# A change to a kernel

A Trainium2 kernel in raw Bass. Each change is traced through the code before it is run; then its result is given, and at the end why.

## The inputs

From the reference program:

~~~python
D_MODEL = 2048
BATCH = 1
SEQ = 128
DEPTH = 1
DEC_BATCH = 1
DEC_SEQ = 256
PAST_LEN = 128
GRID_W = 64
D_MIX = D_MODEL
GLA_WIDTH = D_MIX // 2
GLA_HEADS = 4
GLA_DV = GLA_WIDTH // GLA_HEADS
GLA_DK = GLA_DV // 2
GLA_KDIM = GLA_HEADS * GLA_DK
GLA_RANK = 16
GLA_TAU = 16.0
GLA_CHUNK = 64
HY_WIDTH = D_MIX - GLA_WIDTH
HY_ORDER = 2
HY_SHORT = 3
HY_BANDS = 16
HY_PE_DIM = 1 + 2 * HY_BANDS
HY_FILTER_HIDDEN = 64
HY_TARGET = 1e-2
HY_FAST_PCT = 0.3
HY_SLOW_PCT = 1.5
N_GROUPS = 4
EXP_PER_GROUP = 4
N_EXPERTS = N_GROUPS * EXP_PER_GROUP
TOP_K_IN_GROUP = 2
D_EXPERT = D_MODEL // 4
N_IN_COLS = 2 * GLA_KDIM + 2 * GLA_WIDTH + 2 * GLA_RANK + (HY_ORDER + 1) * HY_WIDTH
EPS = 1e-6
kernel_name = 'hybrid_gla_hyena_hmoe_diffusion_step'
~~~

The reference program's inputs, by name, type and shape:

~~~text
x_prompt: float32 [1, 128, 2048]
x_sample: float32 [1, 256, 2048]
c: float32 [1, 2048]
state_gla_fwd: float32 [1, 1, 4, 128, 256]
state_gla_bwd: float32 [1, 1, 4, 128, 256]
c_ctx: float32 [2048]
w_ada: float32 [1, 2048, 12288]
b_ada: float32 [1, 12288]
g_pre_mix: float32 [1, 2048]
g_post_mix: float32 [1, 2048]
g_pre_ffn: float32 [1, 2048]
g_post_ffn: float32 [1, 2048]
w_in: float32 [1, 2048, 6176]
w_dec_f: float32 [1, 16, 512]
b_dec_f: float32 [1, 512]
w_dec_b: float32 [1, 16, 512]
b_dec_b: float32 [1, 512]
g_gla: float32 [1, 256]
hy_conv_w: float32 [1, 3, 3072]
hy_conv_b: float32 [1, 3072]
hy_w1: float32 [1, 33, 64]
hy_b1: float32 [1, 64]
hy_w2: float32 [1, 64, 64]
hy_b2: float32 [1, 64]
hy_w3: float32 [1, 64, 4096]
hy_freq: float32 [1, 64]
hy_bias: float32 [1, 2, 1024]
g_hy: float32 [1, 1024]
w_out: float32 [1, 2048, 2048]
w_router_grp: float32 [1, 2048, 4]
b_router_grp: float32 [1, 4]
w_router_exp: float32 [1, 2048, 16]
b_router_exp: float32 [1, 16]
w_exp_gate: float32 [1, 16, 2048, 512]
w_exp_up: float32 [1, 16, 2048, 512]
w_exp_down: float32 [1, 16, 512, 2048]
~~~

## The kernel

This version passes the check below. Parts that the changes do not touch are left out, as marked.

~~~python
import math
from contextlib import ExitStack
import numpy as np
import concourse.bass as bass
from concourse import mybir
F32 = mybir.dt.float32
I32 = mybir.dt.int32
ALU = mybir.AluOpType
ACT = mybir.ActivationFunctionType
AX = mybir.AxisListType
P = 128
D = 2048
KT = D // P
SEQ, DEC = 128, 256
NT = (SEQ + DEC) // P
TOK = NT * P
# ... lines 17 to 21 left out
HYW = 1024
HALF = HYW // 2
BANDS, HID = 16, 64
PE_DIM = 1 + 2 * BANDS
# ... lines 26 to 29 left out
NCOL = 512
COL_Q, COL_K, COL_V, COL_G = 0, 512, 1024, 2048
COL_LR, COL_HY = 3072, 3104
SLOT = 4096
RING = 3
BLK = 64
# ... lines 36 to 42 left out
TILES = [[0], [1, 2]]
# ... lines 44 to 49 stand in the diff
    sel = np.zeros((P, 2, P), np.float32)
# ... lines 51 to 63 left out
    same = (i[:, None] // CHUNK) == (i[None, :] // CHUNK)
# ... lines 65 to 67 left out
    even, odd = np.outer(i, w), np.outer(i + 0.5, w)
    ahead = [np.cos(even), np.sin(even), np.cos(odd), np.sin(odd)]
    back = [m.T / n for m, n in zip(ahead[:2] + ahead, (P, P, 2 * P, 2 * P, 2 * P, 2 * P))]
    dft = np.stack(ahead + back, 1)
    pe, decay = np.zeros((PE_DIM, TOK), np.float32), np.zeros((P, NT, HYW), np.float32)
    bands = np.linspace(1e-4, BANDS - 1, BANDS, dtype=np.float32).astype(np.float64)
    rate = np.abs(np.linspace(math.log(1e-2) / 1.5, math.log(1e-2) / 0.3, HYW, dtype=np.float32))
    for tiles in TILES:
# ... lines 76 to 87 left out
    def op(self, ins, sem=None):
        sem = self.step if sem is None else sem
        ins.then_inc(sem, 1)
        self.n[sem.name] = self.n.get(sem.name, 0) + 1
        self.last = (sem, self.n[sem.name])
    def sync(self):
        self.e.wait_ge(*self.last)
ARENA = 26624
MIX = 6144
AT_ARENA = RING * SLOT
AT_HT = AT_ARENA + ARENA
AT_MOD = AT_HT + KT * TOK
# ... lines 100 to 103 left out
def build(nc, T):
    ctx = ExitStack()
    with ctx:
        def sb(name, shape, dt=F32):
            return ctx.enter_context(nc.sbuf_tensor("s_" + name, shape, dt))
        sems = {}
        def S(name):
            if name not in sems:
                sems[name] = ctx.enter_context(nc.semaphore(name))
            return sems[name]
# ... lines 114 to 116 left out
        hT = mem[:, AT_HT:AT_MOD].rearrange("p (k t) -> p k t", k=KT)
# ... lines 118 to 121 left out
        ones = sb("ones", [P, P])
# ... lines 123 to 126 left out
        colB = sb("colB", [P, 96])
        hdn = sb("hdn", [P, TOK])
        stat = sb("stat", [P, 64])
# ... lines 130 to 135 left out
        ident, tri = base[:, 0:P], base[:, P:2 * P]
        sel = base[:, 2 * P:4 * P].rearrange("p (c m) -> p c m", c=2)
# ... lines 138 to 144 left out
        ps = ctx.enter_context(nc.psum_tensor("ps", [P, 8, NCOL], F32))
        def region(start, *shape, rows=P):
            n = int(np.prod(shape))
            assert start + n <= ARENA, (start, n)
            v = arena[0:rows, start:start + n]
            if len(shape) == 1:
                return v
            names = "abcde"[:len(shape)]
            sizes = dict(zip(names, shape))
            return v.rearrange(f"p ({' '.join(names)}) -> p {' '.join(names)}", **sizes)
        x_sb = region(2 * MIX, NT, D)
        y_sb = region(3 * MIX, NT, D)
        h_tm = region(0, NT, D)
        w1s = region(24576, HID, rows=PE_DIM)
        w2s = region(24640, 2 * HID, rows=HID)
        pe_sb = region(24768, TOK, rows=PE_DIM)
        ftmp = region(23552, 2, TOK)
        rowsA = region(25856, P, rows=50)
        rowsB = region(25984, P, rows=96)
        reset = region(26112, TOK)
        one_col = region(26496, 2, 32)
        wlr = region(21504, KT, 2 * RANK)
# ... lines 167 to 172 stand in the diff
        Pb = [region(MIX + 3072 * d, HEADS, TOK) for d in range(2)]
        Bb = [region(MIX + 1536 + 3072 * d, HEADS, TOK) for d in range(2)]
        ksT = [region(2 * MIX + 1536 * d, NT, HEADS * DK) for d in range(2)]
        vtm = region(2 * MIX + 3072, NT, HEADS * DV)
        gtm = region(3 * MIX, NT, HEADS * DV)
# ... lines 178 to 194 stand in the diff
            return v.rearrange(f"p ({' '.join(names)}) -> p {' '.join(names)}", **dict(zip(names, shape)))
        wr = at(AT_GAIN, KT, 32)
# ... lines 197 to 233 left out
        h_dram = nc.dram_tensor("h_rows", [TOK, D], F32).ap()
# ... lines 235 to 240 stand in the diff
        def nth_read(reader, key):
            names = used[uses[key][0]]
            return sum(reader in uses[k][1] for k in names[:uses[key][2]])
        def wait_read(eng, reader, key):
            eng.wait_ge(S(f"free_{reader}{uses[key][0]}"), nth_read(reader, key))
        def take(pe, bank, key, readers=("dve",)):
            assert key not in uses, key
            if used[bank]:
                for r in uses[used[bank][-1]][1]:
                    wait_read(pe, r, used[bank][-1])
            uses[key] = (bank, readers, len(used[bank]) + 1)
            used[bank].append(key)
        def filled(key):
            return S(f"full{uses[key][0]}")
        def read(eng, key):
            bank, _, nth = uses[key]
            eng.wait_ge(S(f"full{bank}"), nth)
            return bank
        def freed(reader, key):
            return S(f"free_{reader}{uses[key][0]}")
# ... lines 261 to 270 left out
        def slot_done(ins, key=None):
# ... lines 272 to 295 left out
        def piece_src(n):
            q, a, b = chunk_place(n // PIECES)
            rows = n % PIECES * 2 * P
            cols = q * D + 2 * a * NCOL
# ... lines 300 to 315 left out
        def _(pe):
            mm, tr = nc.tensor.matmul, nc.tensor.transpose
            pe.wait_ge(S("in_base"), 16)
# ... lines 319 to 330 stand in the diff
                take(pe, bank, key)
                pe.wait_ge(S("chunk_ready"), m + 1)
                for c in range(2):
                    for j in range(2):
                        r = 32 * (2 * a + j)
                        mi = mm(ps[r:r + 32, bank, b * 256:(b + 1) * 256], one_col[:, c, :],
                                chunk_sums(m)[:, c, j * 256:(j + 1) * 256], start=(c == 0), stop=(c == 1),
                                skip_group_check=True)
                mi.then_inc(filled(key), 1)
            ada_at = [0]
            def ada_step():
# ... lines 342 to 344 left out
                for n in range(8):
# ... lines 346 to 351 left out
                    if k == KT - 1 and n == 3:
                        m.then_inc(filled(key), 1)
                slot_done(m, key if k == KT - 1 else None)
# ... lines 355 to 373 stand in the diff
                    m = tr(ps[:, bank, m_ * P:(m_ + 1) * P], mod[:, q, m_ * P:(m_ + 1) * P], ident)
                m.then_inc(filled(f"modT{q}"), 1)
# ... lines 376 to 379 left out
            def project_half(key, kind, w, col0, kh, readers=("act",), between=None, banks=(0, 1, 2, 3),
                             head=iter(()), turn=iter(())):
                n = 4 if kind == "fm" else NT
                v = next_slot(pe, w_block(w, kh * 8 * P, col0))
                for m_ in range(n):
                    bk = f"{key}_{m_}"
                    if kh == 0:
                        take(pe, banks[m_], bk, readers)
                    if m_ == 2 and between:
                        between()
                    for k in range(8):
                        kk = kh * 8 + k
                        if key == "q" and m_ == 0:
                            pe.wait_ge(S("h_modulated"), kk + 1)
                        if kind == "fm":
                            m = mm(ps[:, banks[m_], 0:TOK], v[:, k, m_ * P:(m_ + 1) * P], hT[:, kk, :],
                                   start=(kk == 0), stop=(kk == KT - 1))
                        else:
                            m = mm(ps[:, banks[m_], :], hT[:, kk, m_ * P:(m_ + 1) * P], v[:, k, :],
                                   start=(kk == 0), stop=(kk == KT - 1))
                        if k == 7 and (m_ < n - 1 or kh == 0):
                            if kh == 1:
                                m.then_inc(filled(bk), 1)
                            if m_ == n - 1:
                                slot_done(m)
                        elif k == 7:
                            slot_done(m, bk)
                        if (m_ * 8 + k + 1) % n == 0:
                            next(head, None)
                    next(turn, None)
                if (key, kh) in ADA_SUMS:
                    ada_sum(ADA_SUMS[key, kh])
# ... lines 412 to 459 left out
            def gla_output(h, t):
# ... lines 461 to 470 left out
                for d, c in inter:
                    r = CHUNK * (c % 2)
                    m = mm(ps[r:r + CHUNK, o, 0:DV], Pb[d][:, h, c * CHUNK:(c + 1) * CHUNK],
                           Sst[:, d, STATE_IN[d][c], :], start=False, stop=(d, c) == inter[-1],
                           skip_group_check=True)
                m.then_inc(filled(f"o{h}{t}"), 1)
# ... lines 477 to 485 left out
            def hy_turn(hb, part, banks=(2, 3, 2), chunk=None):
                for t in range(NT):
                    if t == 0:
                        wait_read(pe, "dve", f"hy{hb}{part}_3")
# ... lines 490 to 494 left out
                    m.then_inc(filled(key), 1)
                    if t == NT - 1 and chunk is not None:
                        ada_sum(chunk)
                    yield
# ... lines 499 to 530 stand in the diff
                    wait_read(pe, "act", f"zx{ho // 2}0{NT - 1}")
                for t, table, row, bank in ((0, COS, 0, 3), (0, SIN, 1, 2), (1, COS, 2, 4), (2, COS_ODD, 3, 7),
                                            (1, SIN, 4, 5), (2, SIN_ODD, 5, 6)):
                    transform(zx[:, 0, t, :], table, f"Z{ho}{row}", bank, ("act",) if t == 2 else ("dve",))
            def conv_back(ho):
                for t in range(NT):
                    pe.wait_ge(S("Y_ready"), 6 * ho + 2 * t + 2)
# ... lines 538 to 541 left out
                    m.then_inc(filled(f"c{ho}{t}"), 1)
            project_half("g1", "tm", w_in, COL_G + NCOL, 0)
            project_half("g1", "tm", w_in, COL_G + NCOL, 1, head=gla_head(0))
            for hb, part, ho in HYENA_BLOCKS:
                where = (f"hy{hb}{part}", "fm", w_in, COL_HY + part * HYW + hb * HALF)
                both = ("act", "dve")
# ... lines 548 to 557 left out
                if ho == 0:
                    project_half(*where, 0, both, turn=hy_turn(0, 1, (7, 7, 7), 11))
                else:
# ... lines 561 to 569 stand in the diff
            def turn_y(g, banks):
                pe.wait_ge(*((S("ygla_ready"), NT * HEADS), (S("yhy_ready"), NT))[g])
                for kt in range(8):
# ... lines 573 to 579 left out
                    m.then_inc(filled(f"yT{g}{kt}"), 1)
# ... lines 581 to 681 left out
            pe.sem_inc(S("x_turns"), 1)
# ... lines 683 to 793 left out
        def _(sp):
# ... lines 795 to 843 left out
            for t in range(NT):
                if t == NT - 1:
                    sp.wait_ge(filled("h223"), uses["h223"][2])
                    load_weights(1, 2)
                wait_read(sp, "act", f"h2{t}3")
                sp.dma_start(h_dram[t * P:(t + 1) * P, :], h_tm[:, t, :]).then_inc(S("h_stored"), 16)
# ... lines 850 to 865 left out
            for half in range(2):
                c = slice(half * (D // 2), (half + 1) * (D // 2))
                sp.wait_ge(S("out_ready"), half + 3)
# ... lines 869 to 871 left out
        def _(pool):
            g = Engine(pool, S("pool_step"))
# ... lines 874 to 880 stand in the diff
            for c in range(2):
# ... lines 882 to 890 left out
            for i, name in enumerate(("g_pre_mix", "g_post_mix", "g_pre_ffn", "g_post_ffn")):
# ... lines 892 to 897 stand in the diff
            pool.wait_ge(S("wdec_zero"), 1)
            for j in range(4):
# ... lines 900 to 913 stand in the diff
                else:
                    wait_read(pool, "dve", f"o{h - 1}2")
                for d, name in enumerate(("state_gla_fwd", "state_gla_bwd")):
                    pool.dma_start(Sst[:, d, 2, :], T[name][0, 0, h]).then_inc(S("in_s0"), 16)
                wait_read(pool, "dve", f"upd{h}11")
                for d, name in enumerate(("new_fwd", "new_bwd")):
                    pool.dma_start(T[name][0, 0, h], Sst[:, d, 1, :]).then_inc(S("state_out"), 16)
            for i in range(3):
                rows = slice((NE - 1) * BLK + i * DEC, (NE - 1) * BLK + (i + 1) * DEC)
                pool.dma_start(y_dram[rows, :], T["x_sample"][0]).then_inc(S("y_filled"), 16)
            pool.wait_ge(S("in_base"), 16)
            pool.dma_start(y_dram[Y_ROWS:Y_ROWS + 1, :].rearrange("o (r n) -> (o r) n", r=8), base[2:10, 2 * P:4 * P]
# ... lines 926 to 944 stand in the diff
                               ).then_inc(S("gate_rows"), 16)
            wait_read(pool, "dve", "c32")
            for t in range(NT):
                pool.dma_start(x_sb[:, t, :], x_rows[t]).then_inc(S("in_x_again"), 16)
# ... lines 949 to 961 left out
            pool.dma_start(br[:, 0:NG], T["b_router_grp"].broadcast_to([P, NG])).then_inc(S("in_router"), 16)
            pool.dma_start(br[:, NG:NG + NE], T["b_router_exp"].broadcast_to([P, NE])).then_inc(S("in_router"), 16)
# ... lines 964 to 967 left out
            def fetch(b):
                pool.wait_ge(S("x_turns"), b * 2 + 1)
# ... lines 970 to 1002 left out
        def _(act):
            a = Engine(act, S("act_step"))
# ... lines 1005 to 1018 stand in the diff
            act.wait_ge(S("sT_zero"), 1)
            for c in range(2):
                a.op(A(sT[:, :, c], colA[:, 16 * c:16 * c + 16], ACT.Silu), S("sT_ready"))
            act.wait_ge(S("sin_arg"), 1)
            a.op(A(ftmp[0:HID, 1, :], ftmp[0:HID, 0, :], ACT.Sin), S("hid_ready"))
            def squares(src, junk, col):
                a.sync()
                a.op(A(junk, src, ACT.Square, accum_out=stat[:, col:col + 1]))
            def roots(col, n, width):
# ... lines 1028 to 1049 stand in the diff
            for d in range(2):
                for h in range(HEADS):
# ... lines 1052 to 1113 left out
                conv_middle(0, 1, m_)
# ... lines 1115 to 1136 stand in the diff
                    key = f"yT{g}{kt}"
                    b = read(act, key)
# ... lines 1139 to 1146 left out
            def h_columns2(t, groups=(0, 2)):
                for g in groups:
                    b = read(act, f"h2T{t}{g}")
                    for i in range(4):
                        kt = 4 * g + i
# ... lines 1152 to 1251 left out
            for n, t in enumerate(ORDER):
                for half in range(2):
                    act.wait_ge(S("rows_up"), 2 * n + half + 1)
# ... lines 1255 to 1264 left out
        def _(dve):
# ... lines 1266 to 1268 left out
            def inverse_roots(col, n):
                rms_n[0] += 1
                dve.wait_ge(S("rms"), rms_n[0])
                v.op(ve.reciprocal(stat[:, col:col + n], stat[:, col:col + n]))
                v.sync()
# ... lines 1274 to 1281 stand in the diff
                v.op(ve.tensor_scalar(u, ps[0:n_rows, b, 0:TOK], fcol[0:n_rows, bcol:bcol + 1], fcol[0:n_rows, 2:3],
                                      ALU.add, ALU.mult),
                     freed("dve", key))
                v.sync()
                v.op(ve.tensor_scalar(n, u, 1 / (2 * math.pi), MAGIC, ALU.mult, ALU.add))
                v.sync()
                v.op(ve.tensor_scalar(n, n, MAGIC, None, ALU.subtract))
                v.sync()
                v.op(ve.scalar_tensor_tensor(out=u, in0=n, scalar=-TWO_PI_HI, in1=u, op0=ALU.mult, op1=ALU.add))
                v.sync()
                v.op(ve.scalar_tensor_tensor(out=u, in0=n, scalar=-TWO_PI_LO, in1=u, op0=ALU.mult, op1=ALU.add))
                v.sync()
                v.op(ve.tensor_scalar(u, u, PI_SAFE, -PI_SAFE, ALU.min, ALU.max), S("sin_arg"))
            dve.wait_ge(S("in_mlp"), 16 * 9)
            sine_argument("hid1", 0, HID)
            def mod_chunk(m):
# ... lines 1298 to 1301 left out
                r, cols = slice(64 * a, 64 * a + 64), slice(256 * h, 256 * h + 256)
# ... lines 1303 to 1318 left out
            def ada_steps():
                for m in range(CHUNKS):
# ... lines 1321 to 1324 left out
                    for i in range(PIECES):
                        n = PIECES * m + i
                        dve.wait_ge(S(f"piece{n % 4}"), 32 * (n // 4 + 1))
                        for k in range(2):
# ... lines 1329 to 1338 left out
                            if i == PIECES - 1 and k == 1:
                                v.sync()
                                dve.sem_inc(S("chunk_ready"), 1)
                            yield
            ada = ada_steps()
# ... lines 1344 to 1353 stand in the diff
                b = read(dve, f"modT{q}")
# ... lines 1355 to 1360 left out
            wait_read(dve, "act", f"xT{KT - 1}")
            for kt in range(KT):
                for c, toks in ((0, slice(0, SEQ)), (1, slice(SEQ, TOK))):
                    v.op(ve.tensor_scalar(hT[:, kt, toks], hT[:, kt, toks], modT[:, 1, c, kt:kt + 1],
# ... lines 1365 to 1370 stand in the diff
                    wait_read(dve, "act", f"la{d}{h}")
# ... lines 1372 to 1374 left out
            dve.wait_ge(S("pool_const"), 1)
# ... lines 1376 to 1440 left out
            def meanwhile(h, event):
                if h == 2:
                    run(1)
                    if event % 2 == 1:
                        short_conv(0, 0, event // 2)
                else:
                    run((2, 1, 2, 1, 1, 1, 2, 2)[event])
# ... lines 1448 to 1456 left out
            def short_conv(hb, part, m_):
# ... lines 1458 to 1463 left out
                for tap, w in ((0, colB[:, c:c + 1]), (2, colB[:, 48 + c:49 + c])):
# ... lines 1465 to 1468 left out
                    v.op(ve.scalar_tensor_tensor(out=yw[:, :, to(CHUNK)], in0=uw[:, :, fr(CHUNK)], scalar=w,
                                                 in1=yw[:, :, to(CHUNK)], op0=ALU.mult, op1=ALU.add),
# ... lines 1471 to 1523 stand in the diff
                v.op(ve.tensor_tensor(Yb[:, 0, :], Yb[:, 0, :], temps[0], ALU.subtract), S("Y_ready"))
                v.op(ve.tensor_tensor(Yb[:, 1, :], Yb[:, 1, :], temps[1], ALU.add), S("Y_ready"))
# ... lines 1526 to 1532 left out
                products(Yb[:, 2, :], Yb[:, 3, :], 2, temps[0], temps[2], (temps[1], temps[3]))
# ... lines 1534 to 1540 stand in the diff
                for i, (plus, minus) in enumerate(((temps[0], temps[4]), (temps[2], temps[1]))):
                    v.op(ve.tensor_tensor(Yb[:, 2 + i, :], plus, minus, ALU.add), S("Y_ready"))
                for i, (plus, minus) in enumerate(((temps[0], temps[4]), (temps[2], temps[1]))):
                    v.op(ve.tensor_tensor(Yb[:, 4 + i, :], plus, minus, ALU.subtract), S("Y_ready"))
            def gate_conv(ho):
                if ho == 1:
                    dve.wait_ge(S("state_out"), 32 * HEADS)
                for t in range(NT):
                    b = read(dve, f"c{ho}{t}")
                    dst = zx[:, 0, t, :] if ho % 2 == 0 else z2[:, t, ho // 2, :]
# ... lines 1551 to 1576 left out
            for hb, part, ho in HYENA_BLOCKS[2:]:
                if ho > 0:
                    long_conv(ho - 1)
# ... lines 1580 to 1589 stand in the diff
            inverse_roots(20, NT)
# ... lines 1591 to 1595 left out
            def h_columns2(t, groups=(1, 3)):
                for g in groups:
                    b = read(dve, f"h2T{t}{g}")
                    for i in range(4):
                        kt = 4 * g + i
# ... lines 1601 to 1816 left out
    T = {name: nc.dram_tensor("in_" + name, a.shape, mybir.dt.from_np(a.dtype), kind="ExternalInput").ap()
         for name, a in arrays.items()}
    for name, shape in _OUTS:
        T[name] = nc.dram_tensor("out_" + name, shape, F32, kind="ExternalOutput").ap()
# ... lines 1821 to 1823 left out
~~~

## The check

Each version is built for the chip and then run in the instruction-level simulator with its race detector on. The run must end, and the outputs must be finite and agree with the reference within bounds. A version can fail by a data race, a semaphore race, a deadlock, NaN or inf, wrong values, a read of memory that it has not written, or a refusal by the build. The simulator fills memory that was never written with NaN and refuses most reads of bytes that still belong to an earlier tile.

## Change 1, to the kernel above

~~~diff
--- before.py
+++ after.py
@@ -44,6 +44,8 @@
 NROW = 6
 COS, SIN, COS_ODD, SIN_ODD, BACK = 0, 1, 2, 3, 4
 NTAB = 10
+N_FILT = 4
+SPECTRUM_AT = (1, 3, 5, 0, 4, 2)
 def shape_constants():
     ident = np.eye(P, dtype=np.float32)
     tri = np.triu(np.ones((P, P), np.float32), 1)
@@ -167,6 +169,19 @@
         wdec = region(22016, 2, NCOL)
         lrT = region(23040, TOK)
         fcol = region(23424, 4)
+        decay = region(0, NT, HYW)
+        w3 = region(3072, 2, HYW)
+        ahead = region(5120, 4, P)
+        bias_rows = [region(25152, HALF), region(5632, HALF)]
+        scale_rows = [region(21504, HALF), region(22016, HALF)]
+        norm_part = region(22528, 2, P)
+        hT_flat = hT.rearrange("p k t -> p (k t)")
+        ff = [hT_flat[:, 0:3072].rearrange("p (t d n) -> p t d n", t=NT, d=2), region(MIX, NT, 2, HALF),
+              region(MIX + 3072, NT, 2, HALF), region(0, NT, 2, HALF)]
+        fs = [hT_flat[:, 3072:4608].rearrange("p (t n) -> p t n", t=NT), region(18432, NT, HALF),
+              region(19968, NT, HALF), region(3072, NT, HALF)]
+        other_abs = hT_flat[:, 4608:6144].rearrange("p (t n) -> p t n", t=NT)
+        x_junk = region(MIX + 3072, D)
         qf = region(0, HEADS, TOK)
         kf = region(1536, HEADS, TOK)
         Tb = [region(3072 + 1536 * d, HEADS, TOK) for d in range(2)]
@@ -178,17 +193,12 @@
         Sst = region(21504, 2, 6, DV)
         zx = region(0, 3, NT, HALF)
         hyT = region(4608, 4, TOK)
-        Gs = region(MIX, NROW, HALF)
-        ff = region(MIX + 3072, NT, 2, HALF)
+        spectrum = region(MIX, NROW, HALF)
+        Gs = [spectrum[:, i, :] for i in SPECTRUM_AT]
         Yb = region(MIX + 3072, NROW, HALF)
-        fs = region(MIX + 6144, NT, HALF)
-        temps = [fs[:, 0, :], fs[:, 1, :], fs[:, 2, :], region(15104, HALF), region(15616, HALF), region(17920, HALF)]
-        odd_rows = [temps[3], ff[:, 1, 1, :]]
+        temps = [region(i, HALF) for i in (12288, 12800, 13312, 15104, 15616, 17920)]
         dft = region(MIX + 7680, NTAB, P)
-        decay = region(16384, NT, HALF)
         z2 = region(21504, NT, 2, HALF)
-        w3 = region(24576, HALF)
-        biasr = region(25600, HALF)
         def at(start, *shape, rows=P):
             v = mem[0:rows, start:start + int(np.prod(shape))]
             names = "abc"[:len(shape)]
@@ -235,6 +245,7 @@
         y_dram = nc.dram_tensor("y_slots", [Y_ROWS + 1, D], F32).ap()
         gate_dram = nc.dram_tensor("gate_rows", [2, D], F32).ap()
         prompt_gate = nc.dram_tensor("prompt_gate", [1, D], F32).ap()
+        spec_dram = nc.dram_tensor("filter_spectra", [N_FILT, P, NROW * HALF], F32).ap()
         x_rows = [T["x_prompt"][0], T["x_sample"][0, 0:P], T["x_sample"][0, P:2 * P]]
         out_rows = [T["y_prompt"][0], T["y_sample"][0, 0:P], T["y_sample"][0, P:2 * P]]
         uses, used = {}, {b: [] for b in range(8)}
@@ -319,12 +330,6 @@
             pe.wait_ge(S("in_rowsA"), 16 * 6)
             take(pe, 5, "colA")
             tr(ps[:, 5, 0:50], rowsA, ident[0:50, 0:50]).then_inc(filled("colA"), 1)
-            pe.wait_ge(S("in_rowsB"), 32)
-            take(pe, 4, "colB")
-            tr(ps[:, 4, 0:96], rowsB, ident[0:96, 0:96]).then_inc(filled("colB"), 1)
-            pe.wait_ge(S("in_mlp"), 16 * 9)
-            take(pe, 3, "hid1")
-            mm(ps[0:HID, 3, 0:TOK], w1s, pe_sb, start=True, stop=True).then_inc(filled("hid1"), 1)
             def ada_sum(m):
                 q, a, b = chunk_place(m)
                 key, bank = chunk_key(m), 7
@@ -355,19 +360,105 @@
             def x_turn(kt):
                 take(pe, kt % 2, f"xT{kt}", ("act",))
                 for t in range(NT):
-                    m = tr(ps[:, kt % 2, t * P:(t + 1) * P], h_tm[:, t, kt * P:(kt + 1) * P], ident)
+                    m = tr(ps[:, kt % 2, t * P:(t + 1) * P], x_sb[:, t, kt * P:(kt + 1) * P], ident)
                 m.then_inc(filled(f"xT{kt}"), 1)
+            def x_turns(kts):
+                for kt in kts:
+                    x_turn(kt)
+            def hidden_layer(n):
+                take(pe, 3, f"hid{n}")
+                if n == 1:
+                    pe.wait_ge(S("in_mlp"), 16 * 9)
+                    m = mm(ps[0:HID, 3, 0:TOK], w1s, pe_sb, start=True, stop=True)
+                else:
+                    pe.wait_ge(S("hid_ready"), 1)
+                    m = mm(ps[:, 3, 0:TOK], w2s, ftmp[0:HID, 1, :], start=True, stop=True)
+                m.then_inc(filled(f"hid{n}"), 1)
+            def filter_taps(ho):
+                hb, o = divmod(ho, 2)
+                if ho == 0:
+                    pe.wait_ge(S("in_w3"), 32)
+                    pe.wait_ge(S("hdn_ready"), 1)
+                for t in range(NT):
+                    for d in range(2):
+                        half, key, bank = slice(HID * d, HID * (d + 1)), f"f{ho}{t}{d}", 2 + (2 * t + d) % 4
+                        take(pe, bank, key)
+                        mm(ps[:, bank, :], hdn[half, t * P:(t + 1) * P], w3[half, o, hb * HALF:(hb + 1) * HALF],
+                           start=True, stop=True).then_inc(filled(key), 1)
+            def filter_norms(ho):
+                if ho == 0:
+                    pe.wait_ge(S("pool_const"), 1)
+                pe.wait_ge(S("absf_ready"), NT * (ho + 1))
+                take(pe, 4, f"norm{ho}")
+                for s, tiles in enumerate(TILES):
+                    for t in tiles:
+                        for j in range(4):
+                            m = mm(ps[32 * j:32 * j + 32, 4, s * P:(s + 1) * P], ones[:, 0:32],
+                                   fs[ho][:, t, j * P:(j + 1) * P], start=(t == tiles[0]), stop=(t == tiles[-1]),
+                                   skip_group_check=True)
+                m.then_inc(filled(f"norm{ho}"), 1)
+            def filter_scales(ho):
+                pe.wait_ge(S("norm_inverted"), ho + 1)
+                for s in range(2):
+                    bank = (5, 2)[s]
+                    take(pe, bank, f"R{ho}{s}", ("act",))
+                    for j in range(4):
+                        m = mm(ps[:, bank, j * P:(j + 1) * P], sel[32 * j:32 * j + 2, 0, :],
+                               norm_part[32 * j:32 * j + 2, s, :], start=True, stop=True, skip_group_check=True)
+                    m.then_inc(filled(f"R{ho}{s}"), 1)
+            def filter_spectrum(ho):
+                if ho == 0:
+                    pe.wait_ge(S("in_ahead"), 16)
+                for t, table, row, bank in ((0, COS, 0, 3), (0, SIN, 1, 4), (1, COS, 2, 5), (2, COS_ODD, 3, 2),
+                                            (1, SIN, 4, 3), (2, SIN_ODD, 5, 4)):
+                    pe.wait_ge(S("fsd_ready"), 2 * NT * ho + 2 * t + 1 + table % 2)
+                    take(pe, bank, f"G{ho}{row}")
+                    mm(ps[:, bank, :], ahead[:, table, :], fs[ho][:, t, :] if table % 2 == 0 else ff[ho][:, t, 0, :],
+                       start=True, stop=True).then_inc(filled(f"G{ho}{row}"), 1)
             pe.wait_ge(S("sT_ready"), 2)
             for k in range(KT):
                 ada_step()
-                if k == KT - 8:
-                    pe.wait_ge(S("hid_ready"), 1)
-                    take(pe, 3, "hid2")
-                    mm(ps[:, 3, 0:TOK], w2s, ftmp[0:HID, 1, :], start=True, stop=True).then_inc(filled("hid2"), 1)
+                if k < 2:
+                    hidden_layer(k + 1)
+                elif k == 2:
+                    filter_taps(0)
+                elif k == 3:
+                    pe.wait_ge(S("in_rowsB"), 32)
+                    take(pe, 5, "colB")
+                    tr(ps[:, 5, 0:96], rowsB, ident[0:96, 0:96]).then_inc(filled("colB"), 1)
+                elif k == 4:
+                    filter_norms(0)
+                elif k == 5:
+                    filter_taps(1)
+                elif k == 6:
+                    filter_scales(0)
+                    filter_spectrum(0)
+                elif k == 7:
+                    filter_norms(1)
+                elif k == 8:
+                    filter_taps(2)
+                elif k == 9:
+                    filter_scales(1)
+                    filter_spectrum(1)
                     pe.wait_ge(S("x_scaled"), NT)
-                if KT - 8 <= k < KT - 1:
-                    for kt in range(3 * (k - KT + 8), min(KT, 3 * (k - KT + 8) + 3)):
-                        x_turn(kt)
+                    x_turns(range(0, 3))
+                elif k == 10:
+                    filter_norms(2)
+                    filter_taps(3)
+                    x_turns(range(3, 6))
+                elif k == 11:
+                    filter_scales(2)
+                    filter_spectrum(2)
+                    x_turns(range(6, 9))
+                elif k == 12:
+                    filter_norms(3)
+                    x_turns(range(9, 12))
+                elif k == 13:
+                    x_turns(range(12, 15))
+                elif k == 14:
+                    x_turns(range(15, KT))
+                    filter_scales(3)
+                    filter_spectrum(3)
             def mod_columns(q, bank):
                 take(pe, bank, f"modT{q}")
                 for m_ in range(4):
@@ -499,32 +590,9 @@
             def transform(src, table, key, bank, readers):
                 take(pe, bank, key, readers)
                 mm(ps[:, bank, :], dft[:, table, :], src, start=True, stop=True).then_inc(filled(key), 1)
-            def filter_taps(ho):
-                pe.wait_ge(S("in_w3"), 32 * (ho + 1))
-                if ho == 0:
-                    pe.wait_ge(S("hdn_ready"), 1)
-                for t in range(NT):
-                    for d in range(2):
-                        half, key = slice(HID * d, HID * (d + 1)), f"f{ho}{t}{d}"
-                        take(pe, (7, 4, 5, 6, 7, 4)[2 * t + d], key)
-                        mm(ps[:, uses[key][0], :], hdn[half, t * P:(t + 1) * P], w3[half, :], start=True,
-                           stop=True).then_inc(filled(key), 1)
-            def filter_norms(ho):
-                pe.wait_ge(S("absf_ready"), NT * (ho + 1))
-                for s, tiles in enumerate(TILES):
-                    take(pe, 5 + s, f"norm{ho}{s}")
-                    for t in tiles:
-                        m = mm(ps[:, 5 + s, :], ones[:, :], fs[:, t, :], start=(t == tiles[0]), stop=(t == tiles[-1]))
-                    m.then_inc(filled(f"norm{ho}{s}"), 1)
-            def filter_spectrum(ho):
+            def conv_ahead(ho):
                 if ho == 0:
                     pe.wait_ge(S("in_dft"), 16)
-                for t, table, row, bank in ((0, COS, 0, 4), (0, SIN, 1, 7), (1, COS, 2, 5), (2, COS_ODD, 3, 6),
-                                            (1, SIN, 4, 0), (2, SIN_ODD, 5, 1)):
-                    pe.wait_ge(S("fsd_ready"), 2 * NT * ho + 2 * t + 1 + table % 2)
-                    transform(fs[:, t, :] if table % 2 == 0 else ff[:, t, 0, :], table, f"G{ho}{row}", bank,
-                              ("act",) if t == 2 else ("dve",))
-            def conv_ahead(ho):
                 if ho % 2:
                     wait_read(pe, "dve", f"c{ho - 1}2")
                 else:
@@ -561,9 +629,7 @@
                     project_half(*where, 0, both)
                 if ho > 0:
                     conv_back(ho - 1)
-                filter_taps(ho)
-                project_half(*where, 1, readers=("act", "dve"), between=lambda: filter_norms(ho))
-                filter_spectrum(ho)
+                project_half(*where, 1, both)
                 for _ in hy_turn(hb, part):
                     pass
                 conv_ahead(ho)
@@ -874,7 +940,6 @@
             g.op(nc.gpsimd.memset(sT[:, :, :], 0.0), S("sT_zero"))
             g.op(nc.gpsimd.memset(mod[:, :, :], 0.0), S("rows_zero"))
             g.op(nc.gpsimd.memset(gain[:, :, :], 0.0), S("rows_zero"))
-            g.op(nc.gpsimd.memset(wdec, 0.0), S("wdec_zero"))
             g.op(nc.gpsimd.memset(ones[:, :], 1.0))
             g.op(nc.gpsimd.memset(one_col[:, :, :], 0.0))
             g.sync()
@@ -892,6 +957,41 @@
                 for c in range(2):
                     pool.dma_start(gain[c:P:32, i, :], T[name].rearrange("a (j n) -> (a j) n", j=4)
                                    ).then_inc(S("in_rows"), 16)
+            def load_bias(ho):
+                hb, o = divmod(ho, 2)
+                pool.dma_start(bias_rows[ho % 2], T["hy_bias"][0, o:o + 1, hb * HALF:(hb + 1) * HALF].broadcast_to([P, HALF])
+                               ).then_inc(S(f"in_bias{ho % 2}"), 16)
+            def taps_combined(ho):
+                pool.wait_ge(filled(f"norm{ho}"), uses[f"norm{ho}"][2])
+                g.op(nc.gpsimd.memset(ff[ho][0:1, 0:2, 1, :], 0.0))
+                g.sync()
+                for t in range(NT):
+                    plus, minus = ff[ho][:, t, 0, :], ff[ho][:, t, 1, :]
+                    g.op(nc.gpsimd.tensor_tensor(fs[ho][:, t, :], plus, minus, ALU.add), S("fsd_ready"))
+                    g.op(nc.gpsimd.tensor_tensor(plus, plus, minus, ALU.subtract), S("fsd_ready"))
+            def spectrum_combined(ho):
+                pool.wait_ge(S("spec_parts"), ho + 1)
+                for even, odd, minus in ((ff[ho][:, 2, 1, :], fs[ho][:, 0, :], ff[ho][:, 2, 0, :]),
+                                         (ff[ho][:, 0, 0, :], fs[ho][:, 2, :], ff[ho][:, 1, 0, :])):
+                    g.op(nc.gpsimd.tensor_tensor(minus, even, odd, ALU.subtract), S("spec_whole"))
+                    g.op(nc.gpsimd.tensor_tensor(even, even, odd, ALU.add), S("spec_whole"))
+            def store_spectrum(ho):
+                pool.wait_ge(S("spec_whole"), 4 * (ho + 1))
+                pool.dma_start(spec_dram[ho], ff[ho].rearrange("p t d n -> p (t d n)")).then_inc(S(f"spec_out{ho}"), 16)
+            load_bias(0)
+            load_bias(1)
+            taps_combined(0)
+            spectrum_combined(0)
+            load_bias(2)
+            store_spectrum(0)
+            taps_combined(1)
+            spectrum_combined(1)
+            load_bias(3)
+            taps_combined(2)
+            spectrum_combined(2)
+            taps_combined(3)
+            spectrum_combined(3)
+            g.op(nc.gpsimd.memset(wdec, 0.0), S("wdec_zero"))
             pool.wait_ge(S("h_modulated"), 1)
             pool.dma_start(wlr, w_in[:, COL_LR:COL_LR + 2 * RANK].rearrange("(k p) n -> p k n", p=P)
                            ).then_inc(S("in_lr"), 16)
@@ -900,14 +1000,9 @@
                 r = 32 * j
                 pool.dma_start(wdec[r:r + RANK, 0, :], T["w_dec_f"][0]).then_inc(S("in_dec"), 16)
                 pool.dma_start(wdec[r + RANK:r + 2 * RANK, 1, :], T["w_dec_b"][0]).then_inc(S("in_dec"), 16)
+            for ho in range(1, N_FILT):
+                store_spectrum(ho)
             pool.dma_start(masks[:, :, :], T["k_masks"]).then_inc(S("in_masks"), 16)
-            w3v = T["hy_w3"][0].rearrange("h (d o c) -> h d o c", d=2, o=2)
-            def load_w3(hb, o):
-                for d in range(2):
-                    pool.dma_start(w3[HID * d:HID * (d + 1), :], w3v[:, d, o, hb * HALF:(hb + 1) * HALF]
-                                   ).then_inc(S("in_w3"), 16)
-            pool.wait_ge(S("hdn_ready"), 1)
-            load_w3(0, 0)
             for h in range(HEADS):
                 if h == 0:
                     pool.wait_ge(S("ks_ready"), 2)
@@ -926,19 +1021,12 @@
                            ).then_inc(S("y_filled"), 16)
             wait_read(pool, "dve", "o32")
             wait_read(pool, "act", "o32")
-            pool.dma_start(decay, T["k_decay"][:, :, 0:HALF]).then_inc(S("in_decay"), 16)
             pool.dma_start(dft, T["k_dft"].rearrange("p (i m) -> p i m", m=P)).then_inc(S("in_dft"), 16)
-            for hb in range(2):
-                for o in range(2):
-                    ho = 2 * hb + o
-                    cols = slice(hb * HALF, (hb + 1) * HALF)
-                    if ho > 0:
-                        pool.wait_ge(S("taps_read"), ho)
-                        load_w3(hb, o)
-                        if ho == 2:
-                            pool.dma_start(decay, T["k_decay"][:, :, cols]).then_inc(S("in_decay"), 16)
-                        pool.wait_ge(S("G_done"), ho)
-                    pool.dma_start(biasr, T["hy_bias"][0, o:o + 1, cols].broadcast_to([P, HALF])).then_inc(S("in_bias"), 16)
+            for ho in range(N_FILT):
+                pool.wait_ge(S(f"spec_out{ho}"), 16)
+                if ho > 0:
+                    pool.wait_ge(S("G_read"), ho)
+                pool.dma_start(spectrum.rearrange("p r n -> p (r n)"), spec_dram[ho]).then_inc(S("in_spectrum"), 16)
             pool.wait_ge(S("mod_ready"), 2)
             for c in range(2):
                 pool.dma_start(gate_dram[c].rearrange("(j n) -> j n", j=4), mod[c:P:32, 2, :]
@@ -1005,14 +1093,19 @@
             A = nc.scalar.activation
             def load(dst, src, sem):
                 act.dma_start(dst, src).then_inc(S(sem), 16)
-            load(rowsB[0:72, :], T["hy_conv_w"][0].rearrange("j (m p) -> (j m) p", p=P), "in_rowsB")
-            load(rowsB[72:96, :], T["hy_conv_b"][0].rearrange("(m p) -> m p", p=P), "in_rowsB")
             b2, freq = T["hy_b2"].rearrange("a h -> h a"), T["hy_freq"].rearrange("a h -> h a")
             for dst, src in ((w1s, T["hy_w1"][0]), (w2s[:, 0:HID], T["hy_w2"][0]), (w2s[:, HID:2 * HID], T["hy_w2"][0]),
                              (pe_sb, T["k_pe"]), (fcol[0:HID, 0:1], T["hy_b1"].rearrange("a h -> h a")),
                              (fcol[0:HID, 1:2], b2), (fcol[HID:P, 1:2], b2), (fcol[0:HID, 2:3], freq),
                              (fcol[HID:P, 2:3], freq)):
                 load(dst, src, "in_mlp")
+            w3v = T["hy_w3"][0].rearrange("h (d n) -> h d n", d=2)
+            for d in range(2):
+                load(w3[HID * d:HID * (d + 1), :, :].rearrange("p o n -> p (o n)"), w3v[:, d, :], "in_w3")
+            load(decay, T["k_decay"], "in_decay")
+            load(ahead.rearrange("p i m -> p (i m)"), T["k_dft"][:, 0:4 * P], "in_ahead")
+            load(rowsB[0:72, :], T["hy_conv_w"][0].rearrange("j (m p) -> (j m) p", p=P), "in_rowsB")
+            load(rowsB[72:96, :], T["hy_conv_b"][0].rearrange("(m p) -> m p", p=P), "in_rowsB")
             for t in range(NT):
                 load(x_sb[:, t, :], x_rows[t], "in_x")
             wait_read(act, "dve", "colA")
@@ -1028,22 +1121,48 @@
                 a.sync()
                 s = stat[:, col:col + n]
                 a.op(A(s, s, ACT.Sqrt, bias=stat[:, 62:63], scale=1.0 / width), S("rms"))
-            act.wait_ge(S("in_x"), 16 * NT)
-            for t in range(NT):
-                squares(x_sb[:, t, :], h_tm[:, t, :], t)
-            act.wait_ge(S("eps_ready"), 1)
-            roots(0, NT, D)
-            act.wait_ge(S("sin_arg"), 2)
-            a.op(A(hdn[:, :], ftmp[:, 0, :], ACT.Sin), S("hdn_ready"))
-            def h_columns(name):
-                for kt in range(KT):
-                    b = read(act, f"{name}{kt}")
-                    a.op(A(hT[:, kt, :], ps[:, b, 0:TOK], ACT.Copy), freed("act", f"{name}{kt}"))
-            h_columns("xT")
             def copy_out(key, dst, func=ACT.Copy):
                 b = read(act, key)
                 n = dst.shape[-1]
                 a.op(A(dst, ps[:, b, 0:n], func), freed("act", key))
+            act.wait_ge(S("sin_arg"), 2)
+            a.op(A(hdn[:, :], ftmp[:, 0, :], ACT.Sin), S("hdn_ready"))
+            def tap_sizes(ho):
+                for t in range(NT):
+                    for d in range(2):
+                        wait_read(act, "dve", f"f{ho}{t}{d}")
+                        if d == 1 and ho > 0:
+                            act.wait_ge(S("absf_ready"), NT * ho)
+                        a.op(A((fs[ho], other_abs)[d][:, t, :], ff[ho][:, t, d, :], ACT.Abs), S("abs_done"))
+            def scales_out(ho):
+                for i in range(2):
+                    copy_out(f"R{ho}{i}", scale_rows[i])
+            def x_columns(kts):
+                for kt in kts:
+                    b = read(act, f"xT{kt}")
+                    if kt == 0:
+                        act.wait_ge(S("spec_out0"), 16)
+                    if kt == 12:
+                        act.wait_ge(S("absf_ready"), NT * N_FILT)
+                    a.op(A(hT[:, kt, :], ps[:, b, 0:TOK], ACT.Copy), freed("act", f"xT{kt}"))
+            tap_sizes(0)
+            act.wait_ge(S("in_x"), 16 * NT)
+            for t in range(NT):
+                squares(x_sb[:, t, :], x_junk, t)
+            act.wait_ge(S("eps_ready"), 1)
+            roots(0, NT, D)
+            tap_sizes(1)
+            scales_out(0)
+            tap_sizes(2)
+            scales_out(1)
+            x_columns(range(0, 3))
+            tap_sizes(3)
+            x_columns(range(3, 6))
+            scales_out(2)
+            x_columns(range(6, KT))
+            scales_out(3)
+            for ho in range(1, N_FILT):
+                act.wait_ge(S(f"spec_out{ho}"), 16)
             for m_ in range(4):
                 copy_out(f"q_{m_}", qf[:, m_, :])
             copy_out("lr", lrT)
@@ -1115,22 +1234,15 @@
             for t in range(NT):
                 rows_out(0, 1, t)
             for hb, part, ho in HYENA_BLOCKS[2:]:
-                if ho is not None:
-                    for t in range(NT):
-                        for d in range(2):
-                            wait_read(act, "dve", f"f{ho}{t}{d}")
-                            a.op(A((fs, Gs)[d][:, t, :], ff[:, t, d, :], ACT.Abs), S("abs_done"))
                 for m_ in range(4):
                     conv_middle(hb, part, m_)
-                for i in range(2):
-                    copy_out(f"G{ho}{3 + 2 * i}", odd_rows[i])
                 if hb == 1:
                     wait_read(act, "dve", f"c{ho - 1}2")
                 for t in range(NT):
                     rows_out(hb, part, t)
                 for i in range(2):
-                    if i == 0:
-                        act.wait_ge(S("G_done"), ho + 1)
+                    if i == 0 and ho > 0:
+                        act.wait_ge(S("Y_ready"), 6 * ho)
                     copy_out(f"Z{ho}{3 + 2 * i}", temps[2 + i])
             def y_columns(g):
                 for kt in range(8):
@@ -1274,8 +1386,6 @@
             v.op(ve.memset(stat[:, 62:63], EPS), S("eps_ready"))
             b = read(dve, "colA")
             v.op(ve.tensor_copy(colA[:, :], ps[:, b, 0:50]), freed("dve", "colA"))
-            b = read(dve, "colB")
-            v.op(ve.tensor_copy(colB[:, :], ps[:, b, 0:96]), freed("dve", "colB"))
             def sine_argument(key, bcol, n_rows):
                 b = read(dve, key)
                 u, n = ftmp[0:n_rows, 0, :], ftmp[0:n_rows, 1, :]
@@ -1344,10 +1454,55 @@
             def run(n):
                 for _ in range(n):
                     next(ada)
+            sine_argument("hid2", 1, P)
+            def tap_products(ho):
+                hb = ho // 2
+                if ho == 0:
+                    dve.wait_ge(S("in_decay"), 16)
+                for t in range(NT):
+                    for d in range(2):
+                        key = f"f{ho}{t}{d}"
+                        b = read(dve, key)
+                        v.op(ve.tensor_tensor(ff[ho][:, t, d, :], ps[:, b, :], decay[:, t, hb * HALF:(hb + 1) * HALF],
+                                              ALU.mult), freed("dve", key))
+                for t in range(NT):
+                    dve.wait_ge(S("abs_done"), 2 * (NT * ho + t + 1))
+                    v.op(ve.tensor_tensor(fs[ho][:, t, :], fs[ho][:, t, :], other_abs[:, t, :], ALU.add), S("absf_ready"))
+            def invert_norms(ho):
+                b = read(dve, f"norm{ho}")
+                if ho > 0:
+                    wait_read(dve, "act", f"R{ho - 1}1")
+                v.op(ve.reciprocal(norm_part.rearrange("p s n -> p (s n)"), ps[:, b, 0:2 * P]), freed("dve", f"norm{ho}"))
+                v.sync()
+                dve.sem_inc(S("norm_inverted"), 1)
+            def spectrum_parts(ho):
+                f, q = ff[ho], fs[ho]
+                for row, s_, dst in ((0, 0, f[:, 0, 1, :]), (1, 0, f[:, 1, 1, :]), (2, 1, f[:, 2, 1, :]),
+                                     (3, 1, q[:, 0, :]), (4, 1, f[:, 0, 0, :]), (5, 1, q[:, 2, :])):
+                    b = read(dve, f"G{ho}{row}")
+                    wait_read(dve, "act", f"R{ho}{s_}")
+                    v.op(ve.tensor_tensor(dst, ps[:, b, :], scale_rows[s_], ALU.mult), freed("dve", f"G{ho}{row}"))
+                v.sync()
+                dve.wait_ge(S(f"in_bias{ho % 2}"), 16 * (ho // 2 + 1))
+                for i, dst in enumerate((f[:, 0, 1, :], f[:, 2, 1, :])):
+                    v.op(ve.tensor_tensor(dst, dst, bias_rows[ho % 2], ALU.add), S("spec_parts") if i == 1 else None)
+            tap_products(0)
+            b = read(dve, "colB")
+            v.op(ve.tensor_copy(colB[:, :], ps[:, b, 0:96]), freed("dve", "colB"))
+            invert_norms(0)
+            tap_products(1)
+            spectrum_parts(0)
             inverse_roots(0, NT)
             for t in range(NT):
-                v.op(ve.tensor_scalar(h_tm[:, t, :], x_sb[:, t, :], stat[:, t:t + 1], None, ALU.mult), S("x_scaled"))
-            sine_argument("hid2", 1, P)
+                v.op(ve.tensor_scalar(x_sb[:, t, :], x_sb[:, t, :], stat[:, t:t + 1], None, ALU.mult), S("x_scaled"))
+            invert_norms(1)
+            tap_products(2)
+            spectrum_parts(1)
+            invert_norms(2)
+            tap_products(3)
+            spectrum_parts(2)
+            invert_norms(3)
+            spectrum_parts(3)
             mod_row(0)
             mod_row(1)
             def mod_columns(q, i):
@@ -1365,6 +1520,8 @@
                                           modT[:, 0, c, kt:kt + 1], ALU.mult, ALU.add),
                          S("h_modulated") if c == 1 else None)
             run(26)
+            for ho in range(1, N_FILT):
+                dve.wait_ge(S(f"spec_out{ho}"), 16)
             for d in range(2):
                 for h in range(HEADS):
                     b = read(dve, f"la{d}{h}")
@@ -1471,53 +1628,14 @@
                          freed("dve", key) if tap == 2 else None)
                     if tap == 0:
                         v.sync()
-            def filter_sums(ho, meanwhile):
-                dve.wait_ge(S("in_decay"), 16 * (ho // 2 + 1))
-                for t in range(NT):
-                    for d in range(2):
-                        key = f"f{ho}{t}{d}"
-                        b = read(dve, key)
-                        v.op(ve.tensor_tensor(ff[:, t, d, :], ps[:, b, :], decay[:, t, :], ALU.mult), freed("dve", key))
-                v.sync()
-                dve.sem_inc(S("taps_read"), 1)
-                for t in range(NT):
-                    dve.wait_ge(S("abs_done"), 2 * (NT * ho + t + 1))
-                    v.op(ve.tensor_tensor(fs[:, t, :], fs[:, t, :], Gs[:, t, :], ALU.add), S("absf_ready"))
-                v.op(ve.memset(ff[0:1, 0:2, 1, :], 0.0))
-                v.sync()
-                meanwhile()
-                dve.wait_ge(filled(f"norm{ho}1"), uses[f"norm{ho}1"][2])
-                for t in range(NT):
-                    v.op(ve.tensor_tensor(fs[:, t, :], ff[:, t, 0, :], ff[:, t, 1, :], ALU.add), S("fsd_ready"))
-                    v.op(ve.tensor_tensor(ff[:, t, 0, :], ff[:, t, 0, :], ff[:, t, 1, :], ALU.subtract), S("fsd_ready"))
-                for s in range(2):
-                    b = read(dve, f"norm{ho}{s}")
-                    v.op(ve.reciprocal(temps[4 + s], ps[:, b, :]), freed("dve", f"norm{ho}{s}"))
-            def filter_spectrum(ho):
-                dve.wait_ge(S("in_bias"), 16 * (ho + 1))
-                for row in range(2):
-                    b = read(dve, f"G{ho}{row}")
-                    v.op(ve.tensor_tensor(Gs[:, row, :], ps[:, b, :], temps[4], ALU.mult), freed("dve", f"G{ho}{row}"))
-                for i in range(2):
-                    e = read(dve, f"G{ho}{2 + 2 * i}")
-                    wait_read(dve, "act", f"G{ho}{3 + 2 * i}")
-                    v.op(ve.tensor_tensor(Gs[:, 2 + i, :], ps[:, e, :], odd_rows[i], ALU.add))
-                    v.op(ve.tensor_tensor(Gs[:, 4 + i, :], ps[:, e, :], odd_rows[i], ALU.subtract),
-                         freed("dve", f"G{ho}{2 + 2 * i}"))
-                    v.sync()
-                    for row in (2 + i, 4 + i):
-                        v.op(ve.tensor_tensor(Gs[:, row, :], Gs[:, row, :], temps[5], ALU.mult))
-                v.sync()
-                for row in (0, 2, 4):
-                    v.op(ve.tensor_tensor(Gs[:, row, :], Gs[:, row, :], biasr, ALU.add), S("G_done") if row == 4 else None)
-                v.sync()
             def products(re, im, g, out_re, out_im, swap, re_read=None, im_read=None):
-                v.op(ve.tensor_tensor(out_re, re, Gs[:, g, :], ALU.mult))
-                v.op(ve.tensor_tensor(swap[0], im, Gs[:, g + 1, :], ALU.mult))
-                v.op(ve.tensor_tensor(out_im, re, Gs[:, g + 1, :], ALU.mult), re_read)
-                v.op(ve.tensor_tensor(swap[1], im, Gs[:, g, :], ALU.mult), im_read)
+                v.op(ve.tensor_tensor(out_re, re, Gs[g], ALU.mult))
+                v.op(ve.tensor_tensor(swap[0], im, Gs[g + 1], ALU.mult))
+                v.op(ve.tensor_tensor(out_im, re, Gs[g + 1], ALU.mult), re_read)
+                v.op(ve.tensor_tensor(swap[1], im, Gs[g], ALU.mult), im_read)
                 v.sync()
             def long_conv(ho):
+                dve.wait_ge(S("in_spectrum"), 16 * (ho + 1))
                 zr, zi = read(dve, f"Z{ho}0"), read(dve, f"Z{ho}1")
                 products(ps[:, zr, :], ps[:, zi, :], 0, Yb[:, 0, :], Yb[:, 1, :], temps[0:2],
                          freed("dve", f"Z{ho}0"), freed("dve", f"Z{ho}1"))
@@ -1534,7 +1652,7 @@
                 v.op(ve.tensor_tensor(temps[0], temps[0], temps[1], ALU.subtract))
                 v.op(ve.tensor_tensor(temps[2], temps[2], temps[3], ALU.add))
                 v.sync()
-                products(Yb[:, 4, :], Yb[:, 5, :], 4, temps[4], temps[1], (temps[5], temps[3]))
+                products(Yb[:, 4, :], Yb[:, 5, :], 4, temps[4], temps[1], (temps[5], temps[3]), None, S("G_read"))
                 v.op(ve.tensor_tensor(temps[4], temps[4], temps[5], ALU.subtract))
                 v.op(ve.tensor_tensor(temps[1], temps[1], temps[3], ALU.add))
                 v.sync()
@@ -1580,10 +1698,9 @@
                     if ho == 2:
                         mod_chunk(12)
                     gate_conv(ho - 1)
-                filter_sums(ho, lambda: run(4))
+                run(4)
                 for m_ in range(4):
                     short_conv(hb, part, m_)
-                filter_spectrum(ho)
             long_conv(3)
             run(8)
             gate_conv(3)
~~~

### Trace

1. Hunks in order.
 - Constants: N_FILT and SPECTRUM_AT.
 - Regions: `decay`, `w3`, `ahead`, `bias_rows`, `scale_rows`, `norm_part`, four `ff`/`fs` pairs (pair 0 inside hT), `other_abs`, `x_junk`. Also `spectrum`/`Gs`, `temps`, and the DRAM tensor `spec_dram`.
 - PE: the hidden layers, taps, norms, scales and spectra move between the `ada_step` calls, on banks 2 to 5. xT turns read `x_sb`. The old filter functions go.
 - Pool: `wdec` memset moves later. `taps_combined`, `spectrum_combined`, stores and reloads are added, with `fsd_ready`, `spec_whole`, `spec_out*` and `in_spectrum`.
 - ACT: loads reordered; `tap_sizes`, `scales_out`, `x_columns`.
 - DVE: `tap_products`, `invert_norms`, `spectrum_parts`. `long_conv` waits on `in_spectrum`, and `G_read` is new.

2. Does in-place `ff[3]` damage `decay`? `ff[3][:, t, 1, :]` starts at 1024t+512, exactly `decay[:, t, 512:1024]`, the operand of that multiply. `ff[3][:, t, 0, :]` lies on the half used only by ho 0 and 1. The multiply reads each element before it replaces it, so the in-place write is sound.

3. Does `fs[3]` (3072..4608) overwrite weights PE still needs? Taps 3 use o=1, hb=1: 3072+1024+512 = 4608..5120. The ranges meet at 4608 without overlap. Taps 2 use 3584..4096; ACT has already passed `wait_read(act, "dve", ...)` for every f2 tap. Closed.

4. hT aliases. `ff[0]` fills columns kt 0..7, `fs[0]` 8..11, `other_abs` 12..15. ACT waits for `spec_out0` at kt 0. That store follows `spec_whole` 4, so pool's reads of `fs[0]` are over too. At kt 12 it waits `absf_ready` 12, the last use of `other_abs`. These aliases hold.

5. `x_junk` (9216..11264) lies in `ff[2]`. DVE writes `ff[2]` after `inverse_roots(0, NT)`, whose `rms` wait follows the squares. `scale_rows` for ho+1 need `norm_inverted` ho+2, which DVE gives after `spectrum_parts(ho)`. `norm_part` is rewritten after `wait_read(dve, "act", f"R{ho - 1}1")`. All ordered.

6. Deadlock check. PE's order is taps 0, colB, norm 0, taps 1, scales 0, spectrum 0. DVE's order is `tap_products(0)`, colB, `invert_norms(0)`, `tap_products(1)`, `spectrum_parts(0)`. Taps 4 and 5 of each ho reuse banks 2 and 3 after DVE reads taps 0 and 1. ACT does `tap_sizes(1)` before `scales_out(0)`, which matches. The later pairs interleave the same way: `x_columns(range(0, 3))` precedes `tap_sizes(3)` and PE turns kt 0..2 at k=9 ahead of taps 3. The bank of `ada_step` is in left-out lines. No cycle appears in the printed lines.

7. Norm groups share bank 4. Group s=0 closes before s=1's `start` clears the bits, and each j is its own quadrant. The K=2 scale matmuls start at partitions 32j and write column blocks of one bank. The Trainium skill's PSUM page warns that different row tiles must not write one bank at once. That is a possible chip collision between instructions of one engine. Whether the check models it is not shown, so it stays a lesser concern.

8. Values of the spectrum. SPECTRUM_AT maps row 0 to `f[0,1]`, row 1 to `f[1,1]`, and the sums to `f[2,1]` and `f[0,0]`. The differences go to `f[2,0]` and `f[1,0]`, matching indices 1, 3, 5, 0, 4, 2. Bias goes into `f[:, 2, 1, :]` before the ± split, so both rows get it as before. The arithmetic agrees.

9. Now the hand-over between pool, PE and DVE on one filter. Pool, per t:
 `tensor_tensor(fs[ho][:, t, :], plus, minus, ALU.add)` brings `fsd_ready` to 2t+1;
 `tensor_tensor(plus, plus, minus, ALU.subtract)` brings it to 2t+2.
 Both read `minus = ff[ho][:, t, 1, :]`.
 PE for ho=0: G00 waits 1, G01 waits 2, G02 waits 3, G03 waits 5, G04 waits 4, G05 waits 6.
 DVE row 0 writes `f[:, 0, 1, :]`, row 1 `f[:, 1, 1, :]`, row 2 `f[:, 2, 1, :]`.

10. Can DVE's row 0 write meet pool's read of the same bytes? The write waits for G00 through `read(dve, ...)` and for R00 through ACT. G00 proves only `fsd_ready` ≥ 1, the add at t=0. The subtract at t=0, which takes the count to 2, also reads `ff[0][:, 0, 1, :]`. R00 comes from norms and `norm_inverted`, which carry no pool combination. The `in_bias` wait comes after the six writes, and its first two DMAs precede `taps_combined(0)`. No printed wait orders the two.

11. Row 1: G01 proves count 2, yet both t=1 operations (counts 3 and 4) read `ff[0][:, 1, 1, :]`, the row's destination. Row 2: G02 proves 3, while both t=2 operations (5 and 6) read `ff[0][:, 2, 1, :]`. Row 3 writes `fs[0][:, 0, :]`, which pool finished at 1 and PE read for G00, so it is ordered. Rows 4 and 5 overwrite operands that G01 and G03 have consumed. The gap is rows 0 to 2.

12. Could previous code have hidden this? In the removed `filter_sums`, DVE made both combinations itself and later wrote `Gs`, which lay apart from `ff` and `fs`. Now the combinations are on pool, and DVE writes rows 0 to 2 over the parts of `ff` that they read. For ho=1, PE's thresholds become 7, 8, 9, and the three rows are exposed again; likewise at ho=3, with 19, 20 and 21.

13. Does timing hide it? Pool starts at norm 0, while PE still does `ada_step`, taps 1 and scales 0 before G00. On a usual schedule pool is finished. That is no ordering, and a detector that follows waits should report it. One that credits all increments already made at the wait would stay silent.

14. Later reload: `spectrum` for ho waits `G_read` = ho, attached to the last product reading `Gs[4]`. Each load follows `spec_out{ho}`, and `long_conv` waits 16(ho+1). ACT and DVE wait `spec_out1..3` before reusing the low arena. These are complete.

15. Weighing: deadlock, aliases and values close in the printed lines. The unordered pool read against DVE write at rows 0 to 2 is the first fault met, at `spectrum_parts(0)`. The forecast is a data race, with some chance that the timing keeps it unseen.

Verdict before the run: it fails with a data race (chance of passing: 36 in 100).

### Result

The version failed with a data race.

~~~text
PsumBankConflict: PSUM bank conflict (core 0): PE WRITE(ps) and the earlier PE WRITE(ps) both use PSUM bank 5, partitions 0-31, and nothing orders them: the earlier instruction is PE instruction #85 and engine PE is only synchronized with PE instructions through #74. PSUM collision: two Tensor Engine matmuls from different row tiles (stationary operands at SBUF partitions 0 and 32, tiling mode 32x128) write the same PSUM bank quadrant (partitions 0-127 and 0-127) without ordering. The PE array runs different row tiles of one tiling mode concurrently; on trn2 this is NRT error 1004 (PSUM_COLLISION) at 4 or more fp32 columns per matmul and silently wrong sums at 1-2 columns.
Prior Instruction I-168 :  PE Matmult wait:S[free_dve5]>=4 out=[dt.float32@ps_set+2560:[[4096, 128], [1, 128]]] in=[dt.float32@s_mem_set+34816:[[50176, 2], [1, 128]], dt.float32@s_base_set+256:[[674, 2], [1, 128]]] start_tensor_calc=True stop_tensor_calc=True tile_size=(32, 128) tile_position=(0, 0) 
Current Instruction I-169 :  PE Matmult out=[dt.float32@ps_set+2688:[[4096, 128], [1, 128]]] in=[dt.float32@s_mem_set+1640448:[[50176, 2], [1, 128]], dt.float32@s_base_set+21824:[[674, 2], [1, 128]]] start_tensor_calc=True stop_tensor_calc=True tile_size=(32, 128) tile_position=(32, 0) 
~~~

## Trying a fix

Step 7 found it: I-168 and I-169 are `filter_scales` matmuls j=0 and j=1, row tiles 0 and 32, bank 5. Each needs its predecessor's completion; bank 2 likewise. The separate pool/DVE gap of steps 10 and 11 needs all six `fsd_ready` counts first.

~~~diff
--- before.py
+++ after.py
@@ -406,4 +406,7 @@
                         m = mm(ps[:, bank, j * P:(j + 1) * P], sel[32 * j:32 * j + 2, 0, :],
                                norm_part[32 * j:32 * j + 2, s, :], start=True, stop=True, skip_group_check=True)
+                        if j < 3:
+                            m.then_inc(S("scale_part"), 1)
+                            pe.wait_ge(S("scale_part"), 6 * ho + 3 * s + j + 1)
                     m.then_inc(filled(f"R{ho}{s}"), 1)
             def filter_spectrum(ho):
@@ -1478,4 +1481,5 @@
             def spectrum_parts(ho):
                 f, q = ff[ho], fs[ho]
+                dve.wait_ge(S("fsd_ready"), 2 * NT * (ho + 1))
                 for row, s_, dst in ((0, 0, f[:, 0, 1, :]), (1, 0, f[:, 1, 1, :]), (2, 1, f[:, 2, 1, :]),
                                      (3, 1, q[:, 0, :]), (4, 1, f[:, 0, 0, :]), (5, 1, q[:, 2, :])):
~~~

Each matmul j now starts after j-1 has completed, in banks 5 and 2 alike. Six increments per filter match 6*ho + 3*s + j + 1, and the last matmul still signals `full`. The DVE wait adds no cycle, because pool's six increments wait only for `norm{ho}` and earlier work, not for the rows that DVE reads in the loop. The remaining risk is a fault in left-out lines, such as the bank of `ada_step`, or another race that the early stop hid. Chance of passing: 77 in 100.

The patched version passed the check.

The run confirms that with both hunks the check passes, though not on a chip. The `scale_part` waits cure the collision: each row tile's write ends before the next begins. They give up any overlap of the four matmuls. The `fsd_ready` wait closes the gap of steps 10 and 11, but no run tested it alone. Row 2 needs all six counts; for rows 0 and 1 the counts 2 and 4 would do at ho=0, so there the wait adds more order than the gap needs.

## Why change 1 failed

The deciding rule is in the message and in the Trainium skill's PSUM page: different row tiles of one tiling mode must not write one bank and quadrant at once, and software must order them. Neither disjoint columns nor PE's queue order is enough. Before the change, the removed `filter_norms` contracted `ones[:, :]` over all 128 partitions, so its matmuls were not split into row tiles.

A chip would be harmed: at 128 fp32 columns the message gives error 1004.

The trace in hindsight. The forecast was right, but by a wrong cause: steps 9 to 13 and 15 rest on the Pool/DVE race, while the run stopped at the matmuls of step 7.

Step 7 quoted the right rule, then demoted it: "so it stays a lesser concern". Its collision is open on every schedule, since no wait separates the four matmuls.

Step 15 is false: "is the first fault met". The row-tile collision in `filter_scales(0)` comes before `filter_spectrum(0)`, so before `spectrum_parts(0)` can write.

The second fault is open in the code: count 1 for row 0 leaves the t=0 subtract unordered. No run shows it reported. Step 6 rested partly on left-out `ada_step` lines.

To carry over. When small-K matmuls of one tiling mode take their operands from different start partitions among 0, 32, 64 and 96, check that each row tile writes its own PSUM bank or quadrant or is ordered; disjoint columns and one PE queue do not order them.
